# A change to a kernel

A Trainium2 kernel in raw Bass. Each change is traced through the code before it is run; then its result is given, and at the end why.

## The inputs

From the reference program:

~~~python
D_MODEL = 1024
BATCH = 1
SEQ = 512
DEPTH = 1
HEAD_DIM = 64
A_GROUPS = ((128, 1), (512, 4), (2048, 16))
A_HEADS = 4
B_Q_HEADS = 8
B_KV_HEADS = 2
B_GROUP = B_Q_HEADS // B_KV_HEADS
B_WINDOW = 128
C_HEADS = 4
X_HEADS = 4
MEM_LEN = 256
D_FF = -(-8 * D_MODEL // (3 * 256)) * 256
NUM_BUCKETS = 32
MAX_DISTANCE = 2048
BLOCK = 128
N_A_BIAS = len(A_GROUPS) * A_HEADS
N_BIAS_HEADS = N_A_BIAS + B_Q_HEADS
FGATE_BIAS = 3.0
NEG_INF = -1e30
LN_EPS = 1e-5
ALPHA = (2 * DEPTH) ** 0.25
BETA = (8 * DEPTH) ** -0.25
IN_SPLITS = (
    len(A_GROUPS) * A_HEADS * HEAD_DIM,
    len(A_GROUPS) * A_HEADS * HEAD_DIM,
    len(A_GROUPS) * A_HEADS * HEAD_DIM,
    B_Q_HEADS * HEAD_DIM,
    B_KV_HEADS * HEAD_DIM,
    B_KV_HEADS * HEAD_DIM,
    C_HEADS * HEAD_DIM,
    C_HEADS * HEAD_DIM,
    C_HEADS * HEAD_DIM,
    C_HEADS,
    3 * D_MODEL,
)
IN_WIDTH = sum(IN_SPLITS)
SPLIT_POINTS = [int(p) for p in np.cumsum(IN_SPLITS)[:-1]]
~~~

The reference program's inputs, by name, type and shape:

~~~text
x: float32 [1, 512, 1024]
mem: float32 [1, 256, 1024]
w_in: float32 [1, 1024, 6916]
b_in: float32 [1, 6916]
attn_sinks: float32 [1, 8]
w_branch_a: float32 [1, 256, 1024]
w_branch_b: float32 [1, 512, 1024]
w_branch_c: float32 [1, 256, 1024]
w_mix_out: float32 [1, 1024, 1024]
ln1_g: float32 [1, 1024]
ln1_b: float32 [1, 1024]
w_xq: float32 [1, 1024, 256]
w_xkv: float32 [1, 1024, 512]
w_xo: float32 [1, 256, 1024]
ln2_g: float32 [1, 1024]
ln2_b: float32 [1, 1024]
w_ffn_in: float32 [1, 1024, 5632]
w_ffn_out: float32 [1, 2816, 1024]
ln3_g: float32 [1, 1024]
ln3_b: float32 [1, 1024]
rel_bias: float32 [32, 20]
~~~

## The kernel

This version passes the check below. Parts that the changes do not touch are left out, as marked.

~~~python
from contextlib import ExitStack
import numpy as np
import concourse.bass as bass
from concourse import mybir
from concourse.alu_op_type import AluOpType as ALU
F32 = mybir.dt.float32
F32R = mybir.dt.float32r
BF16 = mybir.dt.bfloat16
ACT = mybir.ActivationFunctionType
P = 128
D = 1024
SEQ = 512
MEM = 256
DH = 64
KT = D // P
TT = SEQ // P
N_AH, N_G = 4, 3
N_BH, N_BKV, N_CH, N_XH = 8, 2, 4, 4
D_FF = 2816
# ... lines 20 to 29 left out
GATES = 3844
# ... lines 31 to 60 left out
T_QA, T_KA, T_KC, T_QB, T_N = 0, 6, 12, 16, 22
T_KB, T_QC, T_MASK, T_RECIP, T_WIDE = T_KA, T_KA + 2, T_KC + 2, T_QA + 2, T_QA + 4
# ... lines 63 to 67 left out
PVBC = 18
PQB = 22
PG = 31
PM = 63
# ... lines 72 to 74 left out
PXO = 77
PF = 79
PO = PF + 2 * (D_FF // P)
P_END = PO + D_FF // P
N_PAIR = D // 256
FF_T = D_FF // P
FF_PAIR = FF_T // 2
FRONT = ([("piece", 18), ("scores", 0), ("piece", 19), ("scores", 1), ("piece", 20), ("scores", 2), ("piece", 21),
          ("scores", 3), ("piece", 22), ("piece", 23), ("piece", 24), ("forward", 0), ("piece", 25), ("piece", 26),
# ... lines 84 to 94 stand in the diff
N_GROUP_PAIRS = 22
C_AT = [0, 128, 384, 768]
C_SCORES_AT = [10, 12, 14, 16]
# ... lines 98 to 108 left out
def make_jobs():
    jobs = []
    for h in range(N_AH):
        base, pair, part = 2048 * h, h - h % 2, h % 2
        even, odd = head_units(pair), head_units(pair + 1)
# ... lines 114 to 116 left out
        for at, kind, b0, first in ((1, "A1", 896, True), (3, "A2", 1408, False)):
# ... lines 118 to 131 left out
        pair, at = h - h % 2, [2048 * h + a for a in C_AT]
# ... lines 133 to 156 left out
    order, split = [], PVBC
# ... lines 158 to 167 left out
        first = 2 * j - 7 if j < 8 else C_SCORES_AT[j - 8]
# ... lines 169 to 171 left out
def build_layer(nc, A, out):
    JOBS = make_jobs() + make_cross_jobs()
# ... lines 174 to 196 left out
    for n, (j, g) in enumerate(group_list):
        kind, h, first, last = JOBS[j][1][g][2:]
        key = (j, "A12" if kind in ("A1", "A2") else kind, h)
# ... lines 200 to 222 left out
    w_f1 = A["w_ffn_in"][0].rearrange("(k p) n -> p k n", p=P)
# ... lines 224 to 227 left out
    with ExitStack() as ctx:
        def sem(name):
            return ctx.enter_context(nc.semaphore(name))
        def sb(name, shape, dt=F32, stack=None):
            return (stack or ctx).enter_context(nc.sbuf_tensor(name, shape, dt))
        sb("pad_base", [P, 96])
        raw = [sb(f"raw{i}", [P, 2048]) for i in range(2)]
        w_hi = [sb(f"w_hi{i}", [P, 1024], F32R) for i in range(2)]
        w_lo = [sb(f"w_lo{i}", [P, 1024], F32R) for i in range(2)]
# ... lines 237 to 242 stand in the diff
        sink = sb("sink", [P, N_BH])
        neg_sink = sb("neg_sink", [P, N_BH])
# ... lines 245 to 253 left out
        with ExitStack() as st:
# ... lines 255 to 266 left out
            cum3 = sb("cum3", [P, TT, 3, N_CH], F32, st)
            cparts = sb("cparts", [P, TT, N_CH, 3], BF16, st)
# ... lines 269 to 274 stand in the diff
        with ExitStack() as st:
            memt_hi = sb("memt_hi", [P, KT, MEM], F32R, st)
# ... lines 277 to 283 stand in the diff
            vbc = sb("vbc", [P, TT, VBC_N], F32, st)
            sb("pad_vbc", [P, LINE_PAD], F32, st)
# ... lines 286 to 291 left out
        with ExitStack() as st:
# ... lines 293 to 305 left out
            sb("hold_p", [P, 4 * 2048 - TT * D - 3 * SEG_N - P - N_BIAS - (SEG_N + 1) // 2 - 3 * N_BIAS - P // 2], F32, st)
# ... lines 307 to 309 left out
            moved = sb("moved", [P, TT * 2 * 24], F32, st)
            shift = sb("shift", [P, 896], BF16, st)
# ... lines 312 to 317 stand in the diff
                sg = sb("sg", [P, 6, 512], F32, st)
                mt = sb("mt", [P, 3, 512], F32, st)
            with ExitStack() as st:
# ... lines 321 to 323 left out
                with ExitStack() as st2:
# ... lines 325 to 338 left out
                xr = sb("xr", [P, SEQ], F32, st)
                xm = sb("xm", [P, SEQ], F32, st)
                sb("pad_c", [P, 2 * KT * SEQ + PAD_V - N_XH // 2 * MEM - 2 * N_XH * DH - 6 * 1024 - 3 * SEQ], F32, st)
                qx = sb("qx", [P, 2, SEQ], F32, st)
                probx = sb("probx", [P, 2, 2048], F32, st)
                ptx = sb("ptx", [P, PT_SLOTS, 512], F32, st)
                ox_hi = sb("ox_hi", [P, 2, SEQ], F32R, st)
# ... lines 346 to 352 stand in the diff
        first_hi, first_lo = sem("first_hi"), sem("first_lo")
        hi_done, lo_done, piece_done = sem("hi_done"), sem("lo_done"), sem("piece_done")
        x_in = {turn: sem(f"x_in{turn[0]}_{turn[1]}") for turn in X_TURNS}
        mem_in, small_in, resid_in = sem("mem_in"), sem("small_in"), sem("resid_in")
        table_src, one_hot_ready, rel_ready = sem("table_src"), sem("one_hot_ready"), sem("rel_ready")
        const_ready = sem("const_ready")
        turned, turn_hi, turn_lo = sem("turned"), sem("turn_hi"), sem("turn_lo")
        mem_turned, mem_hi, mem_lo = sem("mem_turned"), sem("mem_hi"), sem("mem_lo")
        seg_ps, seg_ready, seg_out, table_in = sem("seg_ps"), sem("seg_ready"), sem("seg_out"), sem("table_in")
# ... lines 362 to 373 left out
        abs_ready, act_f, lparts_ready, cum_ps, cum_ready, cumt_ps, cumt_out = (
            sem("abs_ready"), sem("act_f"), sem("lparts_ready"), sem("cum_ps"), sem("cum_ready"), sem("cumt_ps"), sem("cumt_out"))
        o_hi_done, o_lo_done = sem("o_hi_done"), sem("o_lo_done")
        o_ab_hi, o_ab_lo = sem("o_ab_hi"), sem("o_ab_lo")
        sig_done, merged_even, merged_odd = sem("sig_done"), sem("merged_even"), sem("merged_odd")
        merge_step, ffn_step = sem("merge_step"), sem("ffn_step")
        var_done = sem("var_done")
        half_norm = sem("half_norm")
        rows_done, y_done, mean_done, sq_done, rstd_done, norm_done, gb_in = (
            sem("rows_done"), sem("y_done"), sem("mean_done"), sem("sq_done"), sem("rstd_done"), sem("norm_done"), sem("gb_in"))
# ... lines 384 to 389 stand in the diff
                return 48 + h * TT + t
# ... lines 391 to 431 left out
        def split_slot(p):
            for first, n, hi, lo in ((PM + 2, 4, x_hi, x_lo), (PKX, 2, k_hi, k_lo), (PXQ, 2, c_hi, c_lo), (PXO + 1, 1, k_hi, k_lo)):
                if first <= p < first + n:
                    return hi[:, p - first, :], lo[:, p - first, :]
            if p == PXO:
# ... lines 437 to 446 stand in the diff
            if PM + 6 <= p < PM + 8:
                return p - 5
            if PKX <= p < PXQ:
                return PM
            if PXQ <= p < PVX or p == PXO:
                return PM + 8
            if PVX <= p < PXO:
                return p - 5
            if p == PXO + 1:
                return PKX + 1
            if PF <= p < PF + 2:
                return p - 3
            if PF + 2 <= p < PF + 4:
                return PXQ + 2
            if PO + FF_T - N_TAIL <= p < PO + FF_T - 2:
                return PO
            if PO + FF_T - 2 <= p:
                return p - 5
            return p - 1
        def raw_piece(p):
            hi, lo = split_slot(p)
            i, slot = piece_place(p)
# ... lines 469 to 482 left out
        def piece_place(p):
            c = chunk_of(p)
            first = 2 * c if p <= PQB + 4 else 2 * c - 1
# ... lines 486 to 488 left out
        def chunk_loads(c):
            r = raw[c % 2]
            k8 = r[:, :].rearrange("p (k c) -> p k c", k=KT)
# ... lines 492 to 497 left out
            if p < PVBC:
                n0 = 256 * (c - 3)
# ... lines 500 to 505 left out
            if c < 13:
                n0 = QB + 256 * (c - 11)
# ... lines 508 to 510 left out
            if c < 16:
                n0 = QC + 256 * (c - 14)
# ... lines 513 to 523 left out
        CG, CM, CF, CO = 16, 32, 40, 40 + 2 * FF_PAIR
        arrivals = [0, 0]
        arrive_at = {}
        for c in range(CO + FF_PAIR):
            n_dma = 6 // 2 if CG <= c < CM and (c - CG) % 4 == 3 else len(chunk_loads(c)) if c < CG or CM <= c < CF else 1
# ... lines 529 to 534 stand in the diff
            first_chunk = raw[0][:, :].rearrange("p (k c) -> p k c", k=KT)
            for n, (t, hf) in enumerate(X_TURNS):
                if t < 2:
                    cols = slice(512 * hf, 512 * hf + 512)
                    sp.dma_start(x_nat[:, t, cols], A["x"][0, t * P:(t + 1) * P, cols]).then_inc(x_in[t, hf], 16)
                elif hf == 0:
                    sp.dma_start(x_nat[:, t, :], A["x"][0, t * P:(t + 1) * P, :]).then_inc(x_in[t, hf], 16)
                if n == 0:
                    sp.dma_start(first_chunk[:, 0:4, :], chunk_loads(0)[0][1][:, 0:4, :]).then_inc(first_in, 16)
# ... lines 544 to 579 left out
            for i in range(N_PAIR):
                for q in range(4):
                    sp.wait_ge(lo_done, i * 8 + (PG + 2 * q - 2))
                    k8 = raw[q % 2][:, :].rearrange("p (k c) -> p k c", k=KT)
                    if q < 3:
                        n0 = GATES + q * D + i * 256
# ... lines 586 to 589 left out
            for c in range(CM, CF):
                load(c)
                if c == CM:
                    sp.wait_ge(o_ab_lo, N_OUT_AB)
                    sp.wait_ge(o_lo_done, KT - N_OUT_AB)
                    sp.dma_start(resid[:, :, :], A["x"][0].rearrange("(t p) n -> p t n", p=P)).then_inc(resid_in, 16)
                    for i, w in enumerate(("ln1_g", "ln1_b")):
                        sp.dma_start(gb[:, i, :], A[w][0:1, :].to_broadcast([P, D])).then_inc(gb_in, 16)
# ... lines 598 to 616 stand in the diff
            for c in range(2):
                sp.wait_ge(norm_done, 3 * TT + c)
                cols = slice(512 * c, 512 * c + 512)
                sp.dma_start(out[0, (TT - 1) * P:, cols], resid[:, TT - 1, cols]).then_inc(stored, 16)
            sp.wait_ge(stored, 16 * (TT + 1))
        @block.gpsimd
        def _(pool):
# ... lines 624 to 686 left out
            for m in range(N_OUT_AB):
# ... lines 688 to 693 left out
                pool.tensor_tensor(o_lo[:, m, :], qk[:, OUT_TILES[m], :], o_hi[:, m, :].bitcast(F32),
                                   ALU.subtract).then_inc(o_ab_lo, 1)
            def widen_cross(pair):
                c = stat_col("X", 2 * pair, 0)
                pool.wait_ge(rsum_ready, N_OUT - N_AH + pair + 1)
                if pair:
                    pool.wait_ge(recip_ps, N_OUT - N_AH + 1)
# ... lines 701 to 711 stand in the diff
        def _(act):
# ... lines 713 to 720 stand in the diff
                t, hf = n // 2, n % 2
                act.wait_ge(turned, count + 1)
                act.copy(xt_hi[:, 4 * hf:4 * hf + 4, t * P:(t + 1) * P],
                         ps[:, 2 * t + hf, :].rearrange("p (k c) -> p k c", k=4)).then_inc(turn_hi, 1)
            def first_split(q):
                act.wait_ge(first_in, 16)
                cols = slice(512 * q, 512 * q + 512)
                act.copy(w_hi[0][:, cols], raw[0][:, cols]).then_inc((first_hi, hi_done)[q], 1)
# ... lines 729 to 733 left out
            def exps(j, b):
                units = JOBS[j][0][b]
                first = bank_units_end[(j, b)] - len(units)
# ... lines 737 to 909 left out
            split(PF + 2)
            split(PF + 3)
            square(TT + 2)
# ... lines 913 to 942 stand in the diff
        @block.vector
        def _(dve):
# ... lines 945 to 948 left out
                dve.wait_ge(dve_step, chain[0])
# ... lines 950 to 956 stand in the diff
                t, hf = n // 2, n % 2
                dve.wait_ge(turn_hi, count + 1)
                at = (slice(None), slice(4 * hf, 4 * hf + 4), slice(t * P, (t + 1) * P))
                dve.tensor_tensor(xt_lo[at], ps[:, 2 * t + hf, :].rearrange("p (k c) -> p k c", k=4),
                                  f32(xt_hi[at]), ALU.subtract).then_inc(turn_lo, 1)
            def first_rest(q):
                dve.wait_ge((first_hi, hi_done)[q], 1)
# ... lines 964 to 1230 left out
            def gate_iteration(i, last):
                for q in range(8):
                    if 0 < q < 7:
                        gate_rest(i, q + 1, 0)
                    if q >= 6:
# ... lines 1236 to 1261 left out
                        dve.tensor_tensor(ml, mt[:, 0, :], f32(mh), ALU.subtract).then_inc(merge_step, 1)
            gate_iteration(0, False)
            with dve.Fori(1, N_PAIR - 1) as i:
                gate_iteration(i, False)
            gate_iteration(N_PAIR - 1, True)
            def norm_sums(n, halves=(0, 1)):
                t = n % TT
                if n == 0:
# ... lines 1270 to 1276 stand in the diff
                    dve.scalar_tensor_tensor(out=v, in0=v, scalar=ALPHA, in1=ps[:, 2 * t + c, :], op0=ALU.mult, op1=ALU.add,
                                             accum_out=row_sum[:, t, c:c + 1]).then_inc(y_done, 1)
# ... lines 1279 to 1281 left out
                dve.tensor_scalar(neg_mean[:, t:t + 1], row_sum[:, t, 0:1], row_sum[:, t, 1:2], -1.0 / D, ALU.add,
                                  ALU.mult).then_inc(mean_done, 1)
# ... lines 1284 to 1398 left out
            rest_of(PF + 3)
            norm_gamma(TT + 3)
# ... lines 1401 to 1439 stand in the diff
                if t < TT - 1:
                    norm_out(2 * TT + t)
# ... lines 1442 to 1445 left out
        def _(pe):
            def mm3(dst, a_hi, a_lo, b_hi, b_lo, start, stop):
                pe.matmul(dst, a_hi, b_hi, start=start, stop=False)
                pe.matmul(dst, a_lo, b_hi, start=False, stop=False)
                return pe.matmul(dst, a_hi, b_lo, start=False, stop=stop)
            def tile_piece(p, bank, a_hi=xt_hi, a_lo=xt_lo, cols=slice(0, SEQ), at=0, signal=True, ks=range(KT)):
                wh, wl = (w.rearrange("p (k c) -> p k c", k=KT) for w in split_slot(p))
# ... lines 1453 to 1463 left out
            def v_piece(p, k0, nk, cols, place, pick, x_hi=xt_hi, x_lo=xt_lo, tiles=TT):
                s = p % 2
                wh, wl = (w[s][:, 0:nk * cols].rearrange("p (k c) -> p k c", k=nk) for w in (w_hi, w_lo))
                for kk in range(nk):
                    k = k0 + kk
                    for t in range(tiles):
                        bank, c0, first, last = place(t)
# ... lines 1471 to 1725 left out
            def gate_iteration(i, first=False):
# ... lines 1727 to 1739 left out
                for b in range(2):
# ... lines 1741 to 1747 left out
                    wh, wl = (w[p % 2][:, :].rearrange("p (k c) -> p k c", k=KT) for w in (w_hi, w_lo))
# ... lines 1749 to 1755 left out
            def rows_part(p, k, t, n, a_hi, a_lo, start, stop):
                w_h, w_l = split_slot(p)
                cols = slice(n * 512, (n + 1) * 512)
                rows = slice(t * P, (t + 1) * P)
                return mm3(ps[:, 2 * t + n, :], a_hi[:, k, rows], a_lo[:, k, rows], w_h[:, cols], w_l[:, cols], start, stop)
            def rows_tail(p0, n_k, n_tail, t, a_hi, a_lo, ready=None, halves=(0, 1), part=slice(0, None)):
# ... lines 1762 to 1768 stand in the diff
                            ins = rows_part(p0 + k, k, t, n, a_hi, a_lo, k == 0, k == n_k - 1)
                            if k == n_k - 1:
# ... lines 1771 to 1884 left out
            def by_part(q, x, ks, at):
                c_h, c_l = (w.rearrange("p (k c) -> p k c", k=KT) for w in split_slot(PF + q))
                cols = slice(at, at + 256)
                dst = ps[:, q, cols]
# ... lines 1889 to 1905 left out
            for q in range(2, 4):
                pe.wait_ge(lo_done, PF + q + 1)
# ... lines 1908 to 1910 left out
            by_part(0, xt_hi, range(4), 256)
            pe.wait_ge(turn_hi, 4 * TT + 8)
            by_part(0, xt_hi, range(4, KT), 256)
            pe.wait_ge(turn_lo, 4 * TT + 8)
# ... lines 1915 to 1940 stand in the diff
            for t in range(TT):
                rows_tail(PO, FF_T, N_TAIL, t, h_hi, h_lo, lambda k: pe.wait_ge(h_done, k + 1))
def v_piece_two(pe, p, w_hi, w_lo, x_hi, x_lo, ps, k0, tiles, place, mm3, pick, part=range(4)):
    wh, wl = (w[p % 2][:, :].rearrange("p (k c) -> p k c", k=4) for w in (w_hi, w_lo))
    for kk in part:
        k = k0 + kk
        for t in tiles:
            bank, c0 = place(t)
            a_hi, a_lo = pick(x_hi, k, t), pick(x_lo, k, t)
            dst = ps[:, bank, c0:c0 + 256]
            first = k == 0 and c0 == 0
# ... lines 1952 to 1969 left out
~~~

## The check

Each version is built for the chip and then run in the instruction-level simulator with its race detector on. The run must end, and the outputs must be finite and agree with the reference within bounds. A version can fail by a data race, a semaphore race, a deadlock, NaN or inf, wrong values, a read of memory that it has not written, or a refusal by the build. The simulator fills memory that was never written with NaN and refuses most reads of bytes that still belong to an earlier tile.

## Change 1, to the kernel above

~~~diff
--- before.py
+++ after.py
@@ -84,11 +84,27 @@
           ("piece", 27), ("back", 0), ("piece", 28), ("piece", 29), ("turns", 0), ("piece", 30)])
 AMID_SCORES = 24
 GATE_AHEAD = 2
-MIX_ORDER = [2, 3, 0, 1]
+OUT_ORDER = [0, 2, 1, 3]
+N_BLOCK = 2 * (D_FF // P // 2 - 1)
 X_TURNS = [(0, 0), (1, 0), (0, 1), (1, 1), (2, 0), (2, 1), (3, 0), (3, 1)]
 X_BANK = (2, 3, 4, 5, 6, 7, 2, 3)
 BY_HALVES = (TT, TT + 1)
 N_TAIL = 6
+def products_in_order():
+    order = []
+    for n in range(N_BLOCK):
+        order.append(("P1", n))
+        if n:
+            order.append(("P4", n - 1))
+        order.append(("P5", n))
+        if n:
+            order.append(("P3", n - 1))
+        order += [("P6", n), ("P2", n), ("P7", n)]
+    return order + [("P4", N_BLOCK - 1), ("P3", N_BLOCK - 1)]
+PRODUCT = {key: m for m, key in enumerate(products_in_order())}
+LAST = N_BLOCK - 1
+def counted(p):
+    return p if p < PO else p - 2 * N_BLOCK
 def band_at(t):
     return 0 if t == 0 else P + (t - 1) * 256
 N_SELF = 12
@@ -237,6 +253,8 @@
         xt_hi = sb("xt_hi", [P, KT, SEQ], F32R)
         xt_lo = sb("xt_lo", [P, KT, SEQ], F32R)
         ident = sb("ident", [P, P])
+        with ExitStack() as st:
+            u_a = sb("u_a", [P, 512], F32, st)
         spread = sb("spread", [P, 516], BF16)
         upper = sb("upper", [P, 256], BF16)
         bias_t = sb("bias_t", [P, 54])
@@ -269,6 +287,8 @@
             gates_t = sb("gates_t", [P, SEQ], BF16, st)
             pick = sb("pick", [P, 2, N_CH // 2], BF16, st)
             sb("pad_line", [P, PAD_LINE], F32, st)
+        with ExitStack() as st:
+            s3_lo = sb("s3_lo", [P, D], F32R, st)
         norm_part = sb("norm_part", [P, D])
         zero = sb("zero", [P, 256])
         sb("hold_small", [P, HOLD_SMALL - 256])
@@ -277,7 +297,9 @@
             memt_lo = sb("memt_lo", [P, KT, MEM], F32R, st)
         sa = sb("sa", [P, 2, 512])
         ht = sb("ht", [P, 512])
-        sb("hold_mem", [P, 2 * KT * MEM - 3 * 512])
+        s1_hi = sb("s1_hi", [P, D], F32R)
+        s1_lo = sb("s1_lo", [P, D], F32R)
+        w_t1 = sb("w_t1", [P, 4, P])
         with ExitStack() as st:
             qk = sb("qk", [P, T_N, SEQ], F32, st)
             va = sb("va", [P, TT, 768], F32, st)
@@ -312,6 +334,10 @@
         PAD_V = TT * (768 + VBC_N) - KT * SEQ + LINE_PAD
         with ExitStack() as keep:
             resid = sb("resid", [P, TT, D], F32, keep)
+            with ExitStack() as st:
+                s2_hi = sb("s2_hi", [P, D], F32R, st)
+                s2_lo = sb("s2_lo", [P, D], F32R, st)
+                w_t2 = sb("w_t2", [P, 4, P], F32, st)
             gb = sb("gb", [P, 2, D], F32, keep)
             squares = sb("squares", [P, D], BF16, keep)
             with ExitStack() as st:
@@ -346,7 +372,11 @@
                 ox_lo = sb("ox_lo", [P, 2, SEQ], F32R, st)
             with ExitStack() as st:
                 h_hi = sb("h_hi", [P, FF_T, SEQ], F32R, st)
+                with ExitStack() as st2:
+                    sb("hold_h", [P, 6 * SEQ], F32, st2)
+                    sums = sb("sums", [P, 8, 4, 256], F32, st2)
                 h_lo = sb("h_lo", [P, FF_T, SEQ], F32R, st)
+                s3_hi = sb("s3_hi", [P, D], F32R, st)
         ps = ctx.enter_context(nc.psum_tensor("ps", [P, 8, 512], F32))
         raw_in = [sem(f"raw_in{i}") for i in range(2)]
         first_in = sem("first_in")
@@ -384,6 +414,16 @@
         memkv_out, xq_ps, xq_out, zero_ready = sem("memkv_out"), sem("xq_ps"), sem("xq_out"), sem("zero_ready")
         xm_done, ox_hi_done, oxl_done = sem("xm_done"), sem("ox_hi_done"), sem("oxl_done")
         silu_done, h_done = sem("silu_done"), sem("h_done")
+        half_in = [sem(f"half_in{i}") for i in range(2)]
+        left_sum, sum_done, sum3_done, sum_hi, sum_lo = (
+            sem("left_sum"), sem("sum_done"), sem("sum3_done"), sem("sum_hi"), sem("sum_lo"))
+        right_sum = sem("right_sum")
+        t1_done, t2_done, t3_done, t4_done = sem("t1_done"), sem("t2_done"), sem("t3_done"), sem("t4_done")
+        op_hi, op_lo, prod_done = sem("op_hi"), sem("op_lo"), sem("prod_done")
+        seed_done, u2_done, u3_done, c22_done, c12_done = (
+            sem("seed_done"), sem("u2_done"), sem("u3_done"), sem("c22_done"), sem("c12_done"))
+        silu0_done, silu1_done = sem("silu0_done"), sem("silu1_done")
+        m0_done, m1_done, hh_done = sem("m0_done"), sem("m1_done"), sem("hh_done")
         stored = sem("stored")
         def stat_col(kind, h, t):
             if kind == "X":
@@ -437,10 +477,55 @@
                 return c_hi[:, 2, :], c_lo[:, 2, :]
             if PF + 2 <= p < PF + 4:
                 return c_hi[:, PF + 3 - p, :], c_lo[:, PF + 3 - p, :]
+            if p == PO:
+                return s1_hi[:, :], s1_lo[:, :]
             if PO + FF_T - N_TAIL <= p < PO + FF_T - 2:
                 i = 2 * (p - (PO + FF_T - N_TAIL))
                 return (x[:, i:i + 2, :].rearrange("p k c -> p (k c)") for x in (xt_hi, xt_lo))
             return w_hi[p % 2][:, :], w_lo[p % 2][:, :]
+        def quarter(x):
+            return x[:, :].rearrange("p (k c) -> p k c", k=4)
+        def x_sum(j, part):
+            if j == 4:
+                return (xt_hi, xt_lo)[part][:, 0:4, 256:512]
+            return quarter(((s1_hi, s1_lo), (s2_hi, s2_lo), (s3_hi, s3_lo))[j - 1][part])
+        def left_operand(kind, part):
+            x = (xt_hi, xt_lo)[part]
+            if kind == "P1":
+                return x[:, 0:4, 0:256]
+            if kind == "P2":
+                return x[:, 4:8, 0:256]
+            if kind == "P4":
+                return x[:, 4:8, 256:512]
+            return x_sum({"P5": 1, "P6": 2, "P7": 3, "P3": 4}[kind], part)
+        F11, F12, F21, F22, SUM1, SUM2, SUM3, SUM4 = (sums[:, i, :, :] for i in range(8))
+        def w_quarter(n, row, col):
+            k8 = raw[n % 2][:, :].rearrange("p (k c) -> p k c", k=KT)
+            return k8[:, 4 * row:4 * row + 4, P * col:P * col + P]
+        def right_operand(kind, n):
+            if kind == "P1":
+                return w_quarter(n, 0, 0)
+            if kind == "P2":
+                return w_quarter(n, 1, 0)
+            if kind == "P3":
+                return w_quarter(n, 1, 1)
+            if kind == "P5":
+                return w_t1[:, :, :]
+            if kind == "P7":
+                return w_quarter(n, 0, 1)
+            return w_t2[:, :, :]
+        def op_slot(m, part):
+            w = (w_hi, w_lo)[part][m % 4 // 2]
+            return quarter(w[:, 512 * (m % 2):512 * (m % 2) + 512])
+        def bank_a(n):
+            return ps[:, 4 + 2 * (n % 2), 0:256]
+        def bank_b(n):
+            return ps[:, 5 + 2 * (n % 2), 0:256]
+        def bank_c(n):
+            return ps[:, 2 + n % 2, 256:512]
+        def held(n):
+            return u_a if n % 2 == 0 else ht
+        LO, HI = slice(0, 256), slice(256, 512)
         def slot_spent(p):
             if PM + 2 <= p < PM + 6:
                 return PM
@@ -529,6 +614,7 @@
             arrivals[c % 2] += 16 * n_dma
             arrive_at[c] = arrivals[c % 2]
         G_ARR = [32, 64]
+        F_IN = [arrive_at[CF - 2], arrive_at[CF - 1]]
         block = ctx.enter_context(nc.Block())
         @block.sync
         def _(sp):
@@ -598,19 +684,31 @@
             sp.wait_ge(norm_done, TT)
             for i, w in enumerate(("ln2_g", "ln2_b")):
                 sp.dma_start(gb[:, i, :], A[w][0:1, :].to_broadcast([P, D])).then_inc(gb_in, 16)
-            for i in range(FF_PAIR):
-                for q in range(2):
-                    sp.wait_ge(lo_done, i * 4 + (PF + 2 * q - 2))
-                    n0 = i * 256 + q * D_FF
-                    sp.dma_start(raw[q][:, :].rearrange("p (k c) -> p k c", k=KT),
-                                 w_f1[:, :, n0:n0 + 256]).then_inc(raw_in[q], 16)
-            sp.wait_ge(norm_done, 2 * TT)
-            for i, w in enumerate(("ln3_g", "ln3_b")):
-                sp.dma_start(gb[:, i, :], A[w][0:1, :].to_broadcast([P, D])).then_inc(gb_in, 16)
+            for q in range(2):
+                sp.wait_ge(lo_done, PF + 2 * q - 2)
+                sp.dma_start(raw[q][:, :].rearrange("p (k c) -> p k c", k=KT),
+                             w_f1[:, :, q * D_FF:q * D_FF + 256]).then_inc(raw_in[q], 16)
+            for n in range(N_BLOCK):
+                q = n % 2
+                if n < 2:
+                    sp.wait_ge(lo_done, PF + 2 * q + 2)
+                else:
+                    sp.wait_ge(op_lo, PRODUCT["P3", n - 2] + 1)
+                k8 = raw[q][:, :].rearrange("p (k c) -> p k c", k=KT)
+                n0 = (1 + n // 2) * 256 + q * D_FF
+                sp.dma_start(k8[:, 0:4, :], w_f1[:, 0:4, n0:n0 + 256]).then_inc(half_in[q], 16)
+                sp.dma_start(k8[:, 4:8, :], w_f1[:, 4:8, n0:n0 + 256]).then_inc(raw_in[q], 16)
             for n in range(FF_PAIR):
-                sp.wait_ge(lo_done, PO + 2 * n - 2)
+                if n < 2:
+                    sp.wait_ge(op_lo, PRODUCT["P3", LAST - 1 + n] + 1)
+                else:
+                    sp.wait_ge(lo_done, counted(PO + 2 * n - 2))
                 sp.dma_start(raw[n % 2][:, :].rearrange("p (k c) -> p k c", k=2),
                              w_f2[:, 2 * n:2 * n + 2, :]).then_inc(raw_in[n % 2], 16)
+                if n == 1:
+                    sp.wait_ge(prod_done, PRODUCT["P6", LAST] + 1)
+                    for i, w in enumerate(("ln3_g", "ln3_b")):
+                        sp.dma_start(gb[:, i, :], A[w][0:1, :].to_broadcast([P, D])).then_inc(gb_in, 16)
             for t in range(TT - 1):
                 sp.wait_ge(norm_done, 2 * TT + t + 1)
                 sp.dma_start(out[0, t * P:(t + 1) * P, :], resid[:, t, :]).then_inc(stored, 16)
@@ -701,11 +799,31 @@
                 by_head = rsum[:, c:c + 2 * TT].rearrange("p (h t) -> p t h", t=TT)
                 pool.tensor_copy(xw[:, :, :].rearrange("p t (h d) -> p t h d", h=2),
                                  by_head.unsqueeze(3).to_broadcast([P, TT, 2, DH])).then_inc(recip_wide, 1)
+            def left_sums():
+                pool.wait_ge(turn_lo, 4 * TT + 4)
+                pool.tensor_tensor(F11, xt_hi[:, 0:4, LO].bitcast(F32), xt_lo[:, 0:4, LO].bitcast(F32), ALU.add).then_inc(left_sum, 1)
+                pool.tensor_tensor(F12, xt_hi[:, 4:8, LO].bitcast(F32), xt_lo[:, 4:8, LO].bitcast(F32), ALU.add).then_inc(left_sum, 1)
+                pool.wait_ge(left_sum, 1)
+                pool.wait_ge(right_sum, 1)
+                pool.tensor_tensor(SUM3, F11, F21, ALU.subtract).then_inc(sum3_done, 1)
+            def weight_sums(n):
+                pool.wait_ge(half_in[n % 2], 16 * (1 + n // 2))
+                if n:
+                    pool.wait_ge(t2_done, n)
+                    pool.wait_ge(op_lo, PRODUCT["P5", n - 1] + 1)
+                pool.tensor_tensor(w_t1[:, :, :], w_quarter(n, 0, 1), w_quarter(n, 0, 0), ALU.subtract).then_inc(t1_done, 1)
+                pool.wait_ge(raw_in[n % 2], F_IN[n % 2] + 16 * (2 + n // 2))
+                pool.wait_ge(t1_done, n + 1)
+                pool.tensor_tensor(w_quarter(n, 0, 1), w_quarter(n, 1, 1), w_quarter(n, 0, 1), ALU.subtract).then_inc(t3_done, 1)
             for n in range(3 * TT):
                 t = n % TT
                 if n == TT:
                     widen_cross(0)
                     widen_cross(1)
+                if n == 2 * TT:
+                    left_sums()
+                    for b in range(N_BLOCK):
+                        weight_sums(b)
                 pool.wait_ge(var_done, n + 1)
                 pool.tensor_tensor(rstd[:, t:t + 1], var[:, t:t + 1], half[:, 0:1], ALU.pow).then_inc(rstd_done, 1)
         @block.scalar
@@ -713,8 +831,12 @@
             def split(p):
                 c = chunk_of(p)
                 act.wait_ge(raw_in[c % 2], arrive_at[c])
-                if p >= 2:
-                    act.wait_ge(piece_done, slot_spent(p))
+                if p == PO:
+                    act.wait_ge(prod_done, PRODUCT["P5", LAST] + 1)
+                elif PO < p < PO + 3 or PO + FF_T - N_TAIL <= p < PO + FF_T - 2:
+                    act.wait_ge(prod_done, PRODUCT["P7", LAST] + 1 if p == PO + 1 else len(PRODUCT))
+                elif p >= 2:
+                    act.wait_ge(piece_done, counted(slot_spent(p)) if p < PO else counted(slot_spent(p) + 2) - 2)
                 src, hi, _ = raw_piece(p)
                 act.copy(hi, src).then_inc(hi_done, 1)
             def turn_drain(n, count):
@@ -913,30 +1035,109 @@
             square(TT + 3)
             turn_tile(2, 2)
             turn_tile(2, 3)
-            F_BASE = [arrive_at[CF - 2], arrive_at[CF - 1]]
-            def ffn_split(i, q, wrap):
-                p = PF + q
-                slot = (q // 2) % 2
-                act.wait_ge(raw_in[slot], (i + wrap) * 16 + (F_BASE[slot] + 16))
-                act.wait_ge(piece_done, (i + wrap) * 4 + (p - 1))
-                v = raw[slot][:, :].rearrange("p (k c) -> p k c", k=KT)[:, :, (q % 2) * P:(q % 2 + 1) * P]
-                act.copy(w_hi[p % 2][:, :].rearrange("p (k c) -> p k c", k=KT), v).then_inc(hi_done, 1)
-            def ffn_iteration(i, first=False, last=False):
-                for q in range(4):
-                    if last and q == 3:
-                        split(PO)
-                    elif not (first and q < 3):
-                        ffn_split(i, (q + 1) % 4, (q + 1) // 4)
-                    if q < 2:
-                        act.wait_ge(piece_done, i * 4 + (PF + q + 1))
-                        if not first:
-                            act.wait_ge(h_done, i * 2)
-                        act.activation(sa[:, q, :], ps[:, q, :], ACT.Silu).then_inc(silu_done, 1)
-            ffn_iteration(0, first=True)
-            with act.Fori(1, FF_PAIR - 1) as i:
-                ffn_iteration(i)
-            ffn_iteration(FF_PAIR - 1, last=True)
-            for n in range(1, FF_T):
+            def first_silu(q):
+                act.wait_ge(piece_done, PF + q + 1)
+                act.activation(sa[:, q, :], ps[:, q, :], ACT.Silu).then_inc(silu_done, 1)
+            def sum_round(j):
+                if j == 3:
+                    act.wait_ge(sum3_done, 1)
+                else:
+                    act.wait_ge(sum_done, min(j, 3))
+                if j == 4:
+                    act.wait_ge(piece_done, PF + 4)
+                act.copy(x_sum(j, 0), (SUM1, SUM2, SUM3, SUM4)[j - 1]).then_inc(sum_hi, 1)
+            def op_round(kind, n):
+                if n > LAST:
+                    return
+                m = PRODUCT[kind, n]
+                if kind == "P1":
+                    act.wait_ge(half_in[n % 2], 16 * (1 + n // 2))
+                elif kind in ("P2", "P3"):
+                    act.wait_ge(raw_in[n % 2], F_IN[n % 2] + 16 * (2 + n // 2))
+                else:
+                    act.wait_ge({"P5": t1_done, "P6": t2_done, "P7": t3_done, "P4": t4_done}[kind], n + 1)
+                if m >= 4:
+                    act.wait_ge(prod_done, m - 3)
+                else:
+                    act.wait_ge(piece_done, PF + 2)
+                act.copy(op_slot(m, 0), right_operand(kind, n)).then_inc(op_hi, 1)
+            def seed(n):
+                act.wait_ge(prod_done, PRODUCT["P1", n] + 1)
+                if n < 2:
+                    act.wait_ge(h_done, n + 1)
+                elif n % 2:
+                    act.wait_ge(m0_done, 2 * (n // 2))
+                act.copy(bank_c(n), bank_a(n)).then_inc(seed_done, 1)
+            def hold_u2(n):
+                act.wait_ge(prod_done, PRODUCT["P6", n] + 1)
+                if n % 2:
+                    act.wait_ge(h_done, 2 * (n // 2) + 2)
+                act.copy(held(n)[:, LO], bank_c(n)).then_inc(u2_done, 1)
+            def hold_u3(n):
+                act.wait_ge(prod_done, PRODUCT["P7", n] + 1)
+                act.copy(held(n)[:, HI], bank_c(n)).then_inc(u3_done, 1)
+            def silu_left(n):
+                act.wait_ge(prod_done, PRODUCT["P2", n] + 1)
+                act.wait_ge(h_done, n + 1)
+                act.activation(sa[:, 0, LO], bank_a(n), ACT.Silu).then_inc(silu0_done, 1)
+            def silu_right(n):
+                act.wait_ge(prod_done, PRODUCT["P4", n] + 1)
+                act.activation(sa[:, 0, HI], bank_c(n), ACT.Silu).then_inc(silu0_done, 1)
+            def silu_second(n):
+                act.wait_ge(c22_done, n + 1)
+                act.wait_ge(c12_done, n + 1)
+                if n == 0:
+                    act.wait_ge(h_done, 2)
+                else:
+                    act.wait_ge(m1_done, n // 2)
+                act.activation(sa[:, 1, :], u_a[:, :], ACT.Silu).then_inc(silu1_done, 1)
+            def round_first(j):
+                act.wait_ge(m0_done, 2 * j + 2)
+                act.copy(h_hi[:, 2 * j + 2, :], sa[:, 0, :]).then_inc(hh_done, 1)
+            def round_second(j):
+                act.wait_ge(m1_done, j + 1)
+                act.copy(h_hi[:, 2 * j + 3, :], ht[:, :]).then_inc(hh_done, 1)
+            def ffn_block(n):
+                odd, j = n % 2, n // 2 - 1
+                if n:
+                    hold_u3(n - 1)
+                    op_round("P3", n - 1)
+                seed(n)
+                op_round("P6", n)
+                if odd:
+                    silu_right(n - 1)
+                op_round("P2", n)
+                op_round("P7", n)
+                if not odd and n:
+                    round_first(j)
+                hold_u2(n)
+                op_round("P1", n + 1)
+                if odd:
+                    silu_second(n - 1)
+                else:
+                    silu_left(n)
+                op_round("P4", n)
+                op_round("P5", n + 1)
+                if not odd and n:
+                    round_second(j)
+            first_silu(0)
+            sum_round(1)
+            first_silu(1)
+            sum_round(2)
+            op_round("P1", 0)
+            op_round("P5", 0)
+            sum_round(3)
+            for n in range(N_BLOCK):
+                ffn_block(n)
+                if n == 0:
+                    sum_round(4)
+            split(PO)
+            hold_u3(LAST)
+            op_round("P3", LAST)
+            split(PO + 1)
+            round_first(LAST // 2)
+            round_second(LAST // 2)
+            for n in range(2, FF_T):
                 split(PO + n)
             for t in range(TT):
                 square(2 * TT + t)
@@ -950,7 +1151,7 @@
             def f32(ap):
                 return ap.bitcast(F32)
             def rest_of(p):
-                dve.wait_ge(hi_done, p + 1)
+                dve.wait_ge(hi_done, counted(p) + 1)
                 src, hi, lo = raw_piece(p)
                 dve.tensor_tensor(lo, src, f32(hi), ALU.subtract).then_inc(lo_done, 1)
             def turn_drain(n, count):
@@ -1270,7 +1471,7 @@
                     dve.wait_ge(resid_in, 16)
                 for c in halves:
                     if (t, c) == (TT - 1, 1):
-                        dve.wait_ge(piece_done, (PM + KT, PXO + 2, P_END)[n // TT])
+                        dve.wait_ge(piece_done, counted((PM + KT, PXO + 2, P_END)[n // TT]))
                     else:
                         dve.wait_ge(rows_done, (2 * TT - 1) * (n // TT) + 2 * t + c + 1)
                     v = resid[:, t, c * 512:(c + 1) * 512]
@@ -1401,39 +1602,114 @@
             norm_end(TT + 3)
             turn_tile(2, 2)
             turn_tile(2, 3)
-            def ffn_rest(i, q, wrap):
-                p = PF + q
-                slot, s = (q // 2) % 2, p % 2
-                dve.wait_ge(hi_done, (i + wrap) * 4 + (p + 1))
-                v = raw[slot][:, :].rearrange("p (k c) -> p k c", k=KT)[:, :, (q % 2) * P:(q % 2 + 1) * P]
-                dve.tensor_tensor(w_lo[s][:, :].rearrange("p (k c) -> p k c", k=KT), v,
-                                  f32(w_hi[s][:, :]).rearrange("p (k c) -> p k c", k=KT), ALU.subtract).then_inc(lo_done, 1)
-            def ffn_iteration(i, first=False, last=False):
-                for q in range(4):
-                    if last and q == 3:
-                        rest_of(PO)
-                    elif not (first and q < 3):
-                        ffn_rest(i, (q + 1) % 4, (q + 1) // 4)
-                    if q >= 2:
-                        b = q - 2
-                        dve.wait_ge(piece_done, i * 4 + (PF + q + 1))
-                        dve.wait_ge(silu_done, i * 2 + (b + 1))
-                        at = bass.ds(i * 1024 + b * 512, 512)
-                        hh = h_hi[:, :, :].rearrange("p k c -> p (k c)")[:, at]
-                        hl = h_lo[:, :, :].rearrange("p k c -> p (k c)")[:, at]
-                        if not (first and b == 0):
-                            dve.wait_ge(ffn_step, i * 4 + 2 * b)
-                            dve.wait_ge(h_done, i * 2 + b)
-                        dve.tensor_tensor(ht[:, :], ps[:, 2 + b, :], sa[:, b, :], ALU.mult).then_inc(ffn_step, 1)
-                        dve.wait_ge(ffn_step, i * 4 + (2 * b + 1))
-                        dve.tensor_copy(hh, ht[:, :]).then_inc(ffn_step, 1)
-                        dve.wait_ge(ffn_step, i * 4 + (2 * b + 2))
-                        dve.tensor_tensor(hl, ht[:, :], f32(hh), ALU.subtract).then_inc(h_done, 1)
-            ffn_iteration(0, first=True)
-            with dve.Fori(1, FF_PAIR - 1) as i:
-                ffn_iteration(i)
-            ffn_iteration(FF_PAIR - 1, last=True)
-            for n in range(1, FF_T):
+            def first_hidden(b):
+                dve.wait_ge(piece_done, PF + b + 3)
+                dve.wait_ge(silu_done, b + 1)
+                if b:
+                    dve.wait_ge(h_done, 1)
+                dve.tensor_tensor(ht[:, :], ps[:, 2 + b, :], sa[:, b, :], ALU.mult).then_inc(ffn_step, 1)
+                dve.wait_ge(ffn_step, 2 * b + 1)
+                dve.tensor_copy(h_hi[:, b, :], ht[:, :]).then_inc(ffn_step, 1)
+                dve.wait_ge(ffn_step, 2 * b + 2)
+                dve.tensor_tensor(h_lo[:, b, :], ht[:, :], f32(h_hi[:, b, :]), ALU.subtract).then_inc(h_done, 1)
+            def sum_rest(j):
+                dve.wait_ge(sum_hi, j)
+                dve.tensor_tensor(x_sum(j, 1), (SUM1, SUM2, SUM3, SUM4)[j - 1], f32(x_sum(j, 0)), ALU.subtract).then_inc(sum_lo, 1)
+            def op_rest(kind, n):
+                if n > LAST:
+                    return
+                m = PRODUCT[kind, n]
+                dve.wait_ge(op_hi, m + 1)
+                dve.tensor_tensor(op_slot(m, 1), right_operand(kind, n), f32(op_slot(m, 0)), ALU.subtract).then_inc(op_lo, 1)
+            def weight_t2(n):
+                dve.wait_ge(t1_done, n + 1)
+                dve.wait_ge(raw_in[n % 2], F_IN[n % 2] + 16 * (2 + n // 2))
+                if n:
+                    dve.wait_ge(op_lo, PRODUCT["P4", n - 1] + 1)
+                dve.tensor_tensor(w_t2[:, :, :], w_quarter(n, 1, 1), w_t1[:, :, :], ALU.subtract).then_inc(t2_done, 1)
+            def weight_t4(n):
+                dve.wait_ge(op_lo, PRODUCT["P6", n] + 1)
+                dve.tensor_tensor(w_t2[:, :, :], w_quarter(n, 1, 0), w_t2[:, :, :], ALU.subtract).then_inc(t4_done, 1)
+            def add_c22(n):
+                dve.wait_ge(u3_done, n + 1)
+                dve.tensor_tensor(held(n)[:, HI], bank_b(n), held(n)[:, HI], ALU.add).then_inc(c22_done, 1)
+            def add_c12(n):
+                dve.wait_ge(prod_done, PRODUCT["P3", n] + 1)
+                dve.wait_ge(u2_done, n + 1)
+                dve.tensor_tensor(held(n)[:, LO], bank_b(n), held(n)[:, LO], ALU.add).then_inc(c12_done, 1)
+            def times_left(j):
+                dve.wait_ge(prod_done, PRODUCT["P2", 2 * j + 1] + 1)
+                dve.wait_ge(silu0_done, 2 * j + 1)
+                dve.tensor_tensor(sa[:, 0, LO], bank_a(1), sa[:, 0, LO], ALU.mult).then_inc(m0_done, 1)
+            def times_right(j):
+                dve.wait_ge(prod_done, PRODUCT["P4", 2 * j + 1] + 1)
+                dve.wait_ge(silu0_done, 2 * j + 2)
+                dve.tensor_tensor(sa[:, 0, HI], bank_c(1), sa[:, 0, HI], ALU.mult).then_inc(m0_done, 1)
+            def times_second(j):
+                dve.wait_ge(c22_done, 2 * j + 2)
+                dve.wait_ge(c12_done, 2 * j + 2)
+                dve.wait_ge(silu1_done, j + 1)
+                dve.tensor_tensor(ht[:, :], ht[:, :], sa[:, 1, :], ALU.mult).then_inc(m1_done, 1)
+            def hidden_rest(j, second):
+                f = 2 * j + 2 + second
+                dve.wait_ge(hh_done, f - 1)
+                dve.tensor_tensor(h_lo[:, f, :], ht[:, :] if second else sa[:, 0, :], f32(h_hi[:, f, :]),
+                                  ALU.subtract).then_inc(h_done, 1)
+            def ffn_block(n):
+                odd, j = n % 2, n // 2 - 1
+                if n:
+                    add_c22(n - 1)
+                    op_rest("P3", n - 1)
+                weight_t2(n)
+                op_rest("P6", n)
+                if not odd and n:
+                    times_right(j)
+                if odd and n > 1:
+                    hidden_rest(j, 1)
+                op_rest("P2", n)
+                op_rest("P7", n)
+                weight_t4(n)
+                if n:
+                    add_c12(n - 1)
+                op_rest("P1", n + 1)
+                if not odd and n:
+                    hidden_rest(j, 0)
+                    times_second(j)
+                op_rest("P4", n)
+                op_rest("P5", n + 1)
+                if odd:
+                    times_left(n // 2)
+            dve.wait_ge(turn_lo, 4 * TT + 8)
+            dve.tensor_tensor(F21, f32(xt_hi[:, 0:4, HI]), f32(xt_lo[:, 0:4, HI]), ALU.add).then_inc(right_sum, 1)
+            dve.tensor_tensor(F22, f32(xt_hi[:, 4:8, HI]), f32(xt_lo[:, 4:8, HI]), ALU.add).then_inc(right_sum, 1)
+            dve.wait_ge(right_sum, 2)
+            dve.tensor_tensor(SUM1, F21, F22, ALU.add).then_inc(sum_done, 1)
+            dve.wait_ge(left_sum, 2)
+            dve.wait_ge(sum_done, 1)
+            dve.tensor_tensor(SUM2, SUM1, F11, ALU.subtract).then_inc(sum_done, 1)
+            dve.wait_ge(sum_done, 2)
+            dve.tensor_tensor(SUM4, F12, SUM2, ALU.subtract).then_inc(sum_done, 1)
+            sum_rest(1)
+            first_hidden(0)
+            op_rest("P1", 0)
+            op_rest("P5", 0)
+            sum_rest(2)
+            for n in range(N_BLOCK):
+                ffn_block(n)
+                if n == 0:
+                    first_hidden(1)
+                    sum_rest(3)
+                    sum_rest(4)
+            rest_of(PO)
+            add_c22(LAST)
+            op_rest("P3", LAST)
+            times_right(LAST // 2)
+            add_c12(LAST)
+            rest_of(PO + 1)
+            times_second(LAST // 2)
+            hidden_rest(LAST // 2, 0)
+            hidden_rest(LAST // 2, 1)
+            for n in range(2, FF_T):
                 rest_of(PO + n)
             for t in range(TT):
                 norm_sums(2 * TT + t)
@@ -1762,7 +2038,7 @@
                 ks = range(n_k - n_tail, n_k)[part]
                 if t == 0:
                     for k in ks:
-                        pe.wait_ge(lo_done, p0 + k + 1)
+                        pe.wait_ge(lo_done, counted(p0 + k) + 1)
                         if ready:
                             ready(k)
                         for n in range(2):
@@ -1915,26 +2191,59 @@
             by_part(0, xt_lo, range(KT), 256).then_inc(piece_done, 1)
             for q in range(1, 4):
                 tile_piece(PF + q, q, cols=slice(256, 512), at=256)
-            def ffn_piece(i, q):
-                p = PF + q
-                pe.wait_ge(lo_done, i * 4 + (p + 1))
-                wh, wl = (w[p % 2][:, :].rearrange("p (k c) -> p k c", k=KT) for w in (w_hi, w_lo))
-                for k in range(KT):
-                    ins = mm3(ps[:, q, :], wh[:, k, :], wl[:, k, :], xt_hi[:, k, :], xt_lo[:, k, :], k == 0, k == KT - 1)
-                ins.then_inc(piece_done, 1)
-            with pe.Fori(1, FF_PAIR) as i:
-                for q in range(4):
-                    if q == 0:
-                        pe.wait_ge(silu_done, i * 2)
-                    if q == 2:
-                        pe.wait_ge(h_done, i * 2)
-                    ffn_piece(i, q)
+            def product(kind, n):
+                m = PRODUCT[kind, n]
+                pe.wait_ge(op_lo, m + 1)
+                if n == 0 and kind in ("P5", "P6", "P7", "P3"):
+                    pe.wait_ge(sum_lo, {"P5": 1, "P6": 2, "P7": 3, "P3": 4}[kind])
+                if kind == "P1" and n >= 2:
+                    if n % 2:
+                        pe.wait_ge(m0_done, 2 * (n // 2) - 1)
+                    else:
+                        pe.wait_ge(silu0_done, n - 1)
+                elif kind == "P5" and n >= 2:
+                    pe.wait_ge(c12_done, n - 1)
+                elif kind == "P6":
+                    pe.wait_ge(seed_done, n + 1)
+                elif kind == "P7":
+                    pe.wait_ge(u2_done, n + 1)
+                elif kind == "P4":
+                    pe.wait_ge(u3_done, n + 1)
+                elif kind == "P3":
+                    pe.wait_ge(c22_done, n + 1)
+                w_h, w_l = op_slot(m, 0), op_slot(m, 1)
+                x_h, x_l = left_operand(kind, 0), left_operand(kind, 1)
+                dst = (bank_a if kind in ("P1", "P2") else bank_b if kind in ("P5", "P3") else bank_c)(n)
+                clear = kind in ("P1", "P5")
+                for k in range(4):
+                    pe.matmul(dst, w_h[:, k, :], x_h[:, k, :], start=clear and k == 0, stop=False, skip_group_check=True)
+                    pe.matmul(dst, w_l[:, k, :], x_h[:, k, :], start=False, stop=False, skip_group_check=True)
+                    ins = pe.matmul(dst, w_h[:, k, :], x_l[:, k, :], start=False, stop=k == 3, skip_group_check=True)
+                ins.then_inc(prod_done, 1)
+            for n in range(N_BLOCK):
+                product("P1", n)
+                if n:
+                    product("P4", n - 1)
+                product("P5", n)
+                if n:
+                    product("P3", n - 1)
+                product("P6", n)
+                product("P2", n)
+                product("P7", n)
+            product("P4", LAST)
+            product("P3", LAST)
             for k in range(FF_T - N_TAIL):
-                pe.wait_ge(lo_done, PO + k + 1)
+                pe.wait_ge(lo_done, counted(PO + k) + 1)
                 pe.wait_ge(h_done, k + 1)
-                for t in MIX_ORDER:
-                    if k == 0 and t < 2:
-                        pe.wait_ge(h_done, FF_T - 1 + t)
+                for t in OUT_ORDER:
+                    if k == 0 and t == 2:
+                        pe.wait_ge(c12_done, LAST)
+                        pe.wait_ge(silu0_done, LAST)
+                    if k == 0 and t == 1:
+                        pe.wait_ge(silu0_done, LAST + 1)
+                        pe.wait_ge(m0_done, LAST + 1)
+                    if k == 0 and t == 3:
+                        pe.wait_ge(c12_done, LAST + 1)
                     for n in range(2):
                         ins = rows_part(PO + k, k, t, n, h_hi, h_lo, k == 0, False)
                 ins.then_inc(piece_done, 1)
~~~

### Trace

1. Hunks in order.
- Constants: `OUT_ORDER`, `N_BLOCK` = 2*(11-1) = 20, `PRODUCT` (140 entries), and `counted`, which subtracts 40 from p >= PO.
- Buffers: `u_a` before `spread`; `s3_lo` before `norm_part`; `s1_hi`, `s1_lo`, `w_t1` for `hold_mem`; `s2_*`, `w_t2` under `gb`/`squares`; `sums` under `h_lo`; `s3_hi` new after it.
- New semaphores, operand and bank helpers, `split_slot(PO)` in s1, and `F_IN`.
- SP: FFN loads in halves, later ln3 load. Pool: `left_sums`, `weight_sums`. ACT, DVE and PE: seven-product blocks instead of `Fori` loops; output order changed.

2. Algebra. S1=F21+F22, S2=S1-F11, S3=F11-F21, S4=F12-S2. T1=B12-B11, T2=B22-T1, T3=B22-B12, T4=B21-T2. P1+P2 gives C11, and U2=P1+P6. U3=U2+P7 and U3+P5 gives C22. U3+P4 gives C21, since T4 carries the flipped sign. U2+P5+P3 gives C12. This is correct, and `silu_left/right/second` take C11, C21 and (C12, C22) as token LO/HI halves of column tiles 0 and 1.

3. Is a seed written by ACT accumulated on? `bank_c` is bank 2 or 3, columns 256:512, and P6 uses start=False. The Trainium skill's PSUM page says engine writes leave the bits alone. The bits there were set by the last half of pieces PF+2 and PF+3 (`at=256`), and no later block product sets start on banks 2 or 3. P6, P7 and P4 therefore add. P1 and P5 start their own banks 4..7, and P2 and P3 add there.

4. Does the operand order match? Indices are P1(0)=0, P5(0)=1, P6(0)=2, P2(0)=3, P7(0)=4, P1(1)=5, P4(0)=6, P5(1)=7, P3(0)=8. ACT and DVE emit P1, P5, then P6, P2, P7, P1(1), P4(0), P5(1), then P3(0): the same. The last ones are P6(19)=135, P2=136, P7=137, P4=138, P3=139. The ring has four slots, and `prod_done, m - 3` frees the slot of m-4. For m<4, `piece_done, PF + 2` covers PF and PF+1, the last users of w[0] and w[1].

5. PSUM, even block 2. P1(2) waits `silu0_done` 1 (bank 4 read by silu_left(0)). P5(2) waits `c12_done` 1. P6 waits for the seed, P7 for u2, P4 for u3 and P3 for c22. `seed(2)` waits for P1(2), whose `op_hi` copy follows `silu_right(0)` on ACT. Block 3: P1 waits `m0_done` 1 and seed waits `m0_done` 2, covering both DVE reads. P5(3) waits `c12_done` 2. Blocks 0 and 1 wait h_done 1 and 2 before overwriting banks 2 and 3. No open pair remains.

6. SBUF temporaries. `silu_left(n)` waits h_done n+1; h_done is 2j+3 after pair j's first rest, so n=2 wants 3: exact. `hold_u2(3)` waits 4, the second rest of pair 0. `silu_second(2)` waits m1_done 1. `u_a` is rewritten by hold_u2(2) after its wait for P6(2), whose `op_hi` copy follows `silu_second(0)` on ACT. DVE's reread of ht waits for c22, c12 and silu1. `w_t1` is rewritten after t2 and P5's op_lo; `w_t2` after P4's op_lo, then after P6's.

7. Could block 0 deadlock? ACT's P4(0), m=6, needs prod_done 3, i.e. P6(0): sum_lo 2 (before DVE's block 0) and seed_done 1, with h_done 1 from `first_hidden(0)`. P5(1) needs prod_done 4, P2(0), which is free. DVE reaches `sum_rest(3)` after its block 0, which needs nothing from P7(0). PE then runs P7(0), ACT's `hold_u3(0)` passes, and c22 lets P3(0) run.

8. Block 2 to 3. `times_right(0)` needs P4(1), whose u3_done 2 comes first in ACT's block 2. `round_first(0)` gets m0_done 2. `hidden_rest(0,0)` gives h_done 3 for `silu_left(2)`; ACT's P1(3) op precedes that wait. `hidden_rest(0,1)` comes before DVE's P2(3), so `hold_u2(3)` clears. The pattern repeats to block 19; no cycle.

9. Loads. Each slot had 11 FFN arrivals; now 1 + 10 on raw_in, so `arrive_at` for PO still holds. Block n reloads after op_lo of P3(n-2), which follows T4, P7 and T3 on that slot. At n=18, `F_IN + 16*11` is right. Raw quarter (0,1) is overwritten by T3 only after `t1_done`, and P7 waits t3_done.

10. Sums memory. `sums` covers h_lo tiles 6..21, words 14336..22527 past squares. h_lo[6] is first written at j=2, after `sum_rest(4)`. Does Pool write too soon over cross-attention data? Pool reaches `left_sums` after var_done for n=7, which needs the full `PXO + 2` pieces. The PF+2 and PF+3 weights sit in c_hi; `pad_c` subtracts 6*1024 among items before it, suggesting c lies in the first 8704 words, though its declaration is left out. S4 overwrites xt[0:4, HI] after `piece_done, PF + 4`, and F21 was already summed.

11. Other aliases. hold_mem was 2560 words, and 1024+1024+512 = 2560. s2 and w_t2 total 2560 words, exactly gb plus squares; ln3 loads wait for P6(19), the last s2 reader. s3_lo equals norm_part, used again after P7(19). u_a is 2048 bytes; spread, upper, bias_t and the two sinks take at least 1824, and the owners of the last bytes are left out. s3_hi adds 4096 bytes above h_lo; the full total cannot be formed.

12. Output phase. counted(PO)=83=PF+4, matching hi, lo and piece counts. PO in s1 waits P5(19). PO+1=124 is in w[0], holding m=136 and 137, and waits P7(19). PO+2 waits all 140. PO+3 waits count PO+2-40, piece PO+1 done. PO+20 and PO+21 wait for pieces PO+14 and PO+15, the right parities. Order 0,2,1,3: banks 4,5 wait c12 19 and silu0 19; banks 2,3 wait silu0 20 and m0 20; banks 6,7 wait c12 20. h_done totals 2+20=22.

13. Legality. Pool touches only SBUF. DVE takes one PSUM input per instruction. The copy bank_a to bank_c is fp32 on ACT. Matmuls write 256 columns within one bank.

14. No fault found. The riskiest new access is P6 adding onto an ACT-written seed, closed by the still-set bits of banks 2 and 3 and `pe.wait_ge(seed_done, n + 1)`. Residual risk is in unseen allocations: the 224 bytes under u_a and the space for s3_hi. The forecast is a pass.

Verdict before the run: it passes the check (chance of passing: 77 in 100).

### Result

The version passed the check. It also gave the right result on a Trainium2 chip.

## Why change 1 passed

A near version deadlocked:

~~~text
DeadlockException: Deadlock detected!
simulate(): machine quiescent with 12 timeline(s) still parked — deadlock:
  The program has branches, so an instruction said to be still to come may never run.
  Core 0: DVE is stuck at I-3921 (TensorScalarPtr, kernel.py:1478): piece_done (Sem107) is 105 and must be >= 145. Everything found on this core that adds to it has run; PE I-9347 (Matmult, kernel.py:1726) is the last in program order.
  Core 0: SP is stuck at I-299 (DMACopy, kernel.py:718): norm_done (Sem182) is 11 and must be >= 12. DVE I-3929 (TensorScalarPtr, kernel.py:1493) would add 1, but comes 4 instructions after I-3921, where DVE is stuck; 1 more instruction would add to it.
[cut]
~~~

From that version to this one:

~~~diff
--- before.py
+++ after.py
@@ -1472,5 +1472,5 @@
                 for c in halves:
                     if (t, c) == (TT - 1, 1):
-                        dve.wait_ge(piece_done, (PM + KT, PXO + 2, P_END)[n // TT])
+                        dve.wait_ge(piece_done, counted((PM + KT, PXO + 2, P_END)[n // TT]))
                     else:
                         dve.wait_ge(rows_done, (2 * TT - 1) * (n // TT) + 2 * t + c + 1)
~~~

The easiest place to break is the bookkeeping of `piece_done`. The FFN `Fori` loop on PE used to supply 40 increments through `ffn_piece` (10 iterations of 4 pieces). The 140 products now signal `prod_done` instead, so every later target on `piece_done` must drop by `2 * N_BLOCK` = 40. With PF = 79, PO is 123 and `P_END` is 145. Real increments reach 83 before the output pieces, and 22 more give 105. `counted(P_END)` is 105; the two earlier targets, 71 and 79, lie below PO and stay unchanged.

The near version lacked only `counted` in the last-half wait of `norm_sums`. Its message says exactly this: DVE is stuck with piece_done 105 against 145, and everything found that adds to it has run. For n = 11, t = 3, c = 1 the sum never starts, so `norm_done` stays at 11 and SP's wait for 12 is a consequence.

The rule comes from code and message: a wait must name a total that the remaining increments reach. It must also not be too low: 105 is met only after the last output matmul, so the bank is read when finished.

The other large risk, P6, P7 and P4 adding onto an ACT-written seed, holds by the PSUM page: engine writes leave the bits alone, and pieces PF+2 and PF+3 had set them.

The trace in hindsight. Steps 3 to 8 and 12 carried the forecast: bank bits, operand order, waits, and the 40-count shift for hi, lo and piece counts. Step 12 has `counted(PO)=83=PF+4`, which is the arithmetic that matters, but the trace never tests the `P_END` target in `norm_sums`, where the near version stopped. Step 10 leans on the left-out declaration of c_hi, and step 11 on the unseen owners of 224 bytes under `u_a` and on room for `s3_hi`. The pass settles that the build found room and the simulator found no race there; the correct chip result supports the seed for this run, without proving the layouts free of races on the chip.

To carry over. When a loop that increments a shared counter is replaced by one that signals another semaphore, recompute every later absolute target on the old counter, including those in shared helpers such as `norm_sums`, and compare each with the increments that remain.
